# A change to a kernel

A Trainium2 kernel in Tile. Each change is traced through the code before it is run; then its result is given, and at the end why.

## The inputs

From the reference program:

~~~python
D_MODEL = 1024
BATCH = 1
SEQ = 1024
DEPTH = 1
DEC_BATCH = 8
DEC_SEQ = 1
PAST_LEN = 8192
PAGE_SIZE = 128
RMS_EPS = 1e-6
SC_DIM = D_MODEL
SC_WIDTH = 3
SSM_D_INNER = 2 * D_MODEL
SSM_HEAD_DIM = 64
SSM_HEADS = SSM_D_INNER // SSM_HEAD_DIM
SSM_STATE = 128
SSM_GROUPS = 4
SSM_CONV = 4
SSM_CHUNK = 128
SSM_CONV_DIM = SSM_D_INNER + 2 * SSM_GROUPS * SSM_STATE
MEM_LEN = 256
ATTN_HEADS = 4
ATTN_HEAD_DIM = D_MODEL // ATTN_HEADS
ATTN_DIM = ATTN_HEADS * ATTN_HEAD_DIM
N_BRANCHES = 3
FFN_HIDDEN = ((8 * D_MODEL // 3 + 255) // 256) * 256
IN_SIZES = (SC_DIM, SC_DIM, SC_DIM, SSM_D_INNER, SSM_CONV_DIM, SSM_HEADS, ATTN_DIM, N_BRANCHES * D_MODEL)
IN_COLS = sum(IN_SIZES)
kernel_name = 'hybrid_gated_conv_ssd_memattn_step'
~~~

The reference program's inputs, by name, type and shape:

~~~text
x_prompt: float32 [1, 1024, 1024]
x_sample: float32 [8, 1, 1024]
mem_prompt: float32 [1, 256, 1024]
cache_mem_k: float32 [1, 8, 256, 4, 256]
cache_mem_v: float32 [1, 8, 256, 4, 256]
state_conv: float32 [1, 8, 2, 1024]
state_ssm_conv: float32 [1, 8, 3, 3072]
state_ssm: float32 [1, 8, 32, 64, 128]
norm_mix_w: float32 [1, 1024]
w_in: float32 [1, 1024, 12320]
sc_conv_w: float32 [1, 3, 1024]
w_sc_out: float32 [1, 1024, 1024]
ssm_conv_w: float32 [1, 4, 3072]
ssm_conv_b: float32 [1, 3072]
ssm_dt_bias: float32 [1, 32]
ssm_a_log: float32 [1, 32]
ssm_d: float32 [1, 32]
ssm_norm_w: float32 [1, 2048]
w_ssm_out: float32 [1, 2048, 1024]
norm_mem_w: float32 [1, 1024]
w_mem_k: float32 [1, 1024, 1024]
w_mem_v: float32 [1, 1024, 1024]
w_attn_o: float32 [1, 1024, 1024]
w_merge_o: float32 [1, 1024, 1024]
norm_ffn_w: float32 [1, 1024]
w_ffn_gate: float32 [1, 1024, 2816]
w_ffn_up: float32 [1, 1024, 2816]
w_ffn_down: float32 [1, 2816, 1024]
norm_final_w: float32 [1024]
~~~

## The kernel

This version passes the check below. Parts that the changes do not touch are left out, as marked.

~~~python
from collections import deque
from contextlib import ExitStack, nullcontext
import concourse.bass as bass
import concourse.tile as tile
from concourse import mybir
from concourse.masks import make_identity
from concourse._compat import with_exitstack
F32 = mybir.dt.float32
F32R = mybir.dt.float32r
AF = mybir.ActivationFunctionType
ALU = mybir.AluOpType
AX = mybir.AxisListType
PSUM = bass.MemoryType.PSUM
DRAM = bass.MemoryType.DRAM
P = 128
D = 1024
T = 1024
NS = 8
TT = T + NS
NCH = 3
CW = TT // NCH
HT = TT // 2
HC = HT // 2
KD = D // P
# ... lines 25 to 32 left out
AH = 4
# ... lines 34 to 37 left out
def tile_kernel(ctx: ExitStack, tc, a, o):
    nc = tc.nc
    V, S, G, PE, SY = nc.vector, nc.scalar, nc.gpsimd, nc.tensor, nc.sync
# ... lines 41 to 45 left out
    wp = ctx.enter_context(tc.tile_pool(name="weights", bufs=3))
    ap_ = ctx.enter_context(tc.tile_pool(name="acts", bufs=12))
# ... lines 48 to 50 left out
    mm_stack = ExitStack()
    pmm = [None]
    def mm_ps(name):
        return pmm[0].tile([P, NCH, 512], F32, tag="mm", name=name)
# ... lines 55 to 57 left out
        return dp.tile(shape, F32, tag=name, name=name)
    def act_tile(part, name, dt=F32R, shape=(P, TT)):
        return ap_.tile(list(shape), dt, tag=part, name=name)
    THIRDS = ((252, 0, 260), (512, 260, 772), (1024, 772, TT))
    def flat(ps):
        return ps.rearrange("p n c -> p (n c)")[:, 252 : 252 + TT]
    def thirds(ps, x):
        f = ps.rearrange("p n c -> p (n c)")
        for at, lo, hi in THIRDS:
# ... lines 67 to 80 left out
    def rsqrt(pool, out, src, n, shape, name):
# ... lines 82 to 84 left out
        ins = S.activation(t, v, AF.Sqrt)
# ... lines 86 to 88 left out
        V.scalar_tensor_tensor(out, t, 1.5, out, op0=ALU.add, op1=ALU.mult)
# ... lines 90 to 105 left out
    loaded = {}
    def load_raw(src, name):
        raw = wp.tile([P, 1024], F32, tag="raw", name=name + "r")
        if len(src.shape) == 3:
            in_turn("raw", SY.dma_start(raw.rearrange("p (k c) -> p k c", k=src.shape[1]), src))
        else:
            in_turn("raw", SY.dma_start(raw, src))
        return raw
    class Step:
        def __init__(self, src, name, run):
            self.src, self.name, self.run = src, name, run
        def __call__(self):
            self.run()
    def run_next(*queues):
        q = [f for d in queues for f in d]
        (queues[0] or queues[-1]).popleft()
        if len(q) > 1 and isinstance(q[1], Step):
            loaded[q[1].name] = load_raw(q[1].src, q[1].name)
        q[0]()
    def weights(src, name):
        raw = loaded.pop(name, None)
        if raw is None:
            raw = load_raw(src, name)
        hi = wp.tile([P, 1024], F32R, tag="whi", name=name + "h")
        lo = wp.tile([P, 1024], F32R, tag="wlo", name=name + "l")
        in_turn("hi", S.copy(hi, raw))
        in_turn("lo", V.tensor_sub(lo, raw, f32(hi)))
        return hi, lo
    def ev_tile(name, shape=(P, TT + 4), dt=F32):
        return ev.tile(list(shape), dt, tag="ev", name=name)
    def split_act(src, name):
        hi = act_tile("ah", name + "h")
        lo = act_tile("al", name + "l")
# ... lines 139 to 151 left out
    seam, owed = [], []
    def gemm(w, acts, name, width=P, off=0):
        hi, lo = w
        ps = mm_ps(name)
        nk = len(acts)
        n = int(pace[0] + pace[1])
        pace[1] += pace[0] - n
        marks = [nk * i // n for i in range(n)]
        between = seam.pop() if seam else None
        for k, (ah, al) in enumerate(acts):
            if between is not None:
                between(k)
            if k == 1 and owed:
                owed.pop()()
            for _ in range(marks.count(k)):
                tick()
            ks = slice(k * width + off, k * width + off + P)
            for i, (wt, x) in enumerate(((hi, ah), (hi, al), (lo, ah))):
                for po, xc in thirds(ps, x):
                    PE.matmul(po, wt[:, ks], xc, start=(k == 0 and i == 0), stop=(k == nk - 1 and i == 2))
        return ps
    def wblock(w, col):
        return w[:, col : col + P].rearrange("(k p) c -> p k c", p=P)
    HS = [slice(0, HT), slice(HT, TT)]
    pst = [None]
    freed = [None]
    count = [0]
# ... lines 179 to 183 left out
    def halves_of(ps, x, at=0):
# ... lines 185 to 191 left out
    def st_split(src, name, n=1024):
# ... lines 193 to 197 left out
    def st_ps(tag, name):
        return pst[0].tile([P, 2, 512], F32, tag=tag, name=name)
    def st_prod(forms, ps, w, off, f, start):
        for kt in range(4):
# ... lines 202 to 223 left out
    def st_sums(src1, src2, nm, sums, behind=None):
# ... lines 225 to 239 left out
    def st_begin(src1, src2, nm, sums):
        raw1, raw2 = st_raw(src1, f"{nm}r1"), st_raw(src2, f"{nm}r2")
        wA = st_split(raw1, f"{nm}A")
        sa = sums(f"{nm}sa")
        V.tensor_add(sa[:, :512], raw2[:, :512], raw2[:, 512:])
        V.tensor_add(sa[:, 512:], sa[:, :512], raw1[:, :512])
        wS = st_split(sa, f"{nm}S")
        return raw1, raw2, sa, wA, wS
    def strassen(src1, src2, forms, nm, sums, outs, early=None, after_t3=None, ready=None, hook=None, add=False, begun=None, mid=None):
# ... lines 249 to 254 left out
        pa, pb = (st_ps(t, f"{nm}{t}") for t in tags[:2])
# ... lines 256 to 306 left out
        V.tensor_tensor(o22, o22, hv(pa), op=ALU.subtract)
        prod(pb, wT, 512, "B22", False)
        V.tensor_tensor(o12, o12, hv(pb), op=ALU.subtract)
# ... lines 310 to 316 left out
    def split_to(hi, lo, src, behind=None):
        S.copy(hi, src)
        with nullcontext() if behind is None else tc.issue_after(behind):
            V.tensor_sub(lo, src, f32(hi))
    xT_d = dram("xT_d", [KD, P, TT])
    sc_d = dram("sc_d", [8, P, TT])
    yb_d = dram("yb_d", [16, P, TT])
    at_d = dram("at_d", [8, P, TT])
    gt_d = dram("gt_d", [24, P, TT])
    mg_d = dram("mg_d", [KD, P, TT])
    yr_d = dram("yr_d", [KD, P, TT])
    yg_d = dram("yg_d", [KD, P, TT])
# ... lines 329 to 353 left out
    xn = [(act_tile("ah", f"xnh{k}"), act_tile("al", f"xnl{k}")) for k in range(KD)]
    xw = [act_tile(("ah", "al")[k % 2], f"xw{k}", F32) for k in range(KD)]
    with tc.tile_pool(name="p0", bufs=1) as p0, tc.tile_pool(name="pop", bufs=1, space=PSUM) as pop:
        ps_b0, ps_c0 = (
            [pop.tile([P, 512], F32, tag=f"{n}{i}", name=f"ps_{n}{i}") for i in range(3)] for n in ("B", "C")
# ... lines 359 to 376 left out
        ps = sm_ps("ps_mix")
# ... lines 378 to 381 left out
        at = 0
        for key, src, n in (
            ("mem", a["norm_mem_w"], 8),
            ("ffn", a["norm_ffn_w"], 8),
            ("ssn", a["ssm_norm_w"], 16),
            ("scw", a["sc_conv_w"], 24),
            ("scb", a["ssm_conv_b"], 24),
# ... lines 389 to 418 left out
        def part(g):
            c0, n = parts[g]
# ... lines 421 to 424 left out
        def to_xn(g, k, ps):
# ... lines 426 to 429 left out
            ins = S.copy(hi[:, c], xc)
# ... lines 431 to 437 left out
        def tokens(g, ks):
            n = parts[g][1]
            ps = ahead_.pop(0) if ahead_ else turned(g, ks)
            for i, k in enumerate(ks):
                ins = to_xn(g, k, ps[:, i * n : (i + 1) * n])
# ... lines 443 to 459 left out
        def root_of(g):
            m = len(srcs[g])
            cs = slice(2 * g, 2 * g + m)
            ins = rsqrt(p0, rst[:, cs], st[:, cs], D, [P, m], f"x{m}")
# ... lines 464 to 486 left out
        def first_products(g, k):
            c, n = part(g), parts[g][1]
            ah, al = xn[k]
# ... lines 490 to 537 left out
        for u, ps in zip(firsts, (ps_b0, ps_c0)):
# ... lines 539 to 545 left out
        for u, ps in zip(firsts, (ps_b0, ps_c0)):
# ... lines 547 to 552 left out
        ps = sm_ps(f"ps_h{nr}_{q0}")
# ... lines 554 to 568 left out
    W = 9 * HEADS
# ... lines 570 to 574 left out
        ps = sm_ps("ps_dtT")
# ... lines 576 to 583 left out
    def dt_tiles():
        mx, u, z, z2, q = (pd_.tile([P, W], F32, tag=n, name=n) for n in ("mx", "u", "z", "z2", "q"))
# ... lines 586 to 589 left out
        V.tensor_scalar(mx, x0, 0.0, None, op0=ALU.max)
        V.scalar_tensor_tensor(u, x0, -1.0, x0, op0=ALU.mult, op1=ALU.min)
        S.activation(u, u, AF.Exp)
        V.tensor_scalar(z, u, 2.0, None, op0=ALU.add)
# ... lines 594 to 599 left out
        V.scalar_tensor_tensor(q, q, 1.0, z, op0=ALU.add, op1=ALU.mult)
        V.scalar_tensor_tensor(dt_flat, q, 2.0, mx, op0=ALU.mult, op1=ALU.add)
# ... lines 602 to 608 left out
        ps = sm_ps("ps_ac")
# ... lines 610 to 624 left out
        for half in range(2):
# ... lines 626 to 642 left out
        ps = sm_ps("ps_ex")
# ... lines 644 to 673 left out
    def sc_pairs(ct):
        accs = []
        for i in (ct, ct + 1):
            o = []
            def outs(i=i, o=o):
# ... lines 679 to 681 left out
            pa = strassen(
# ... lines 683 to 694 left out
        pend.extend([steps.popleft() for _ in range(2)])
        def outs():
            o.extend([pa_["u"](f"b{ct}"), pa_["u"](f"b{ct + 1}")])
            return o[0][:, HS[0]], o[0][:, HS[1]], None, o[1][:, HS[1]]
        pa = strassen(
# ... lines 700 to 726 left out
    def xbc_pair(c1, c2, after_t3=None):
        us = []
        def outs():
            us.extend([pa_["u"](f"u{c1}"), pa_["u"](f"u{c2}")])
            return us[0][:, 3 : 3 + HT], us[0][:, 3 + HT : 3 + TT], None, us[1][:, 3 + HT : 3 + TT]
        pa = strassen(
# ... lines 733 to 739 left out
        ps = proj(C_Z + i * P, f"z{i}")
# ... lines 741 to 743 left out
    def plain_pair(col, dst, i, nm, func, hook=None, after_t3=None):
        os = []
        def outs():
            os.extend([pa_["u"](f"{nm}{i}"), pa_["u"](f"{nm}{i + 1}")])
            return os[0][:, HS[0]], os[0][:, HS[1]], None, os[1][:, HS[1]]
        pa = strassen(
# ... lines 750 to 755 left out
        ins = S.activation(os[1][:, HS[0]], pa, func, scale=-1.0).ins
# ... lines 757 to 764 left out
    def sp_tile(shape, tag, name, bufs=2, at="ssd"):
        return pool[at].tile(shape, F32, tag=tag, bufs=bufs, name=name)
    def bc_rows():
        ps = sm_ps("psbc")
# ... lines 769 to 782 left out
        samp[p] = act_tile(("ah", "al")[p % 2], f"st{p}", F32), samp["r"]
# ... lines 784 to 820 left out
        pend.extend([steps.popleft() for _ in range(n)])
        pair()
        assert not pend
    def ssd_pieces(g, xg, bcg, hold):
# ... lines 825 to 889 left out
            py = sm_ps("py" + nm)
# ... lines 891 to 900 left out
        def third(c):
# ... lines 902 to 905 left out
            if c == 0:
                s_new = sp_tile([P, 512], "s", "s" + nm, at="ssy")
                ins = V.tensor_copy(s_new, pss)
            else:
                s_new = state["next"]
                ins = V.tensor_tensor(s_new, pss, s_new, op=ALU.add)
# ... lines 912 to 936 left out
        for c in range(NCK + 1):
# ... lines 938 to 942 left out
            def p2(c=c):
                if c > 0:
                    ins = third(c - 1)
# ... lines 946 to 962 left out
        zs = act_tile(("ah", "al")[t % 2], f"zs{g}{t}", F32)
# ... lines 964 to 1013 left out
        for half in range(2):
# ... lines 1015 to 1029 left out
    def form_tiles(f, kt, mk):
        pair = [mk(part, f"{f}{kt}{part}", shape=(P, 2, HT)) for part in ("ah", "al")]
        xforms[f] += [tuple(t[:, i, :] for t in pair) for i in range(2)]
    def fx_tile(part, name, shape):
        return pfx.tile(list(shape), F32R, tag=part, name=name)
# ... lines 1035 to 1039 left out
        for kt in (k0, k0 + 1):
            split_to(*xforms[f][kt], raw(kt))
    def make_forms():
        for k0 in (0, 2):
            for kt in (k0, k0 + 1):
                b11, b12, _, _ = halves(kt)
                V.tensor_sub(b11, b12, b11)
            split_form("T1", k0, fx_tile, lambda kt: halves(kt)[0])
        for k0 in (0, 2):
            for kt in (k0, k0 + 1):
                b11, b12, _, b22 = halves(kt)
                V.tensor_sub(raw3[kt // 2][:, HS[kt % 2]], b22, b12)
                V.tensor_sub(b22, b11, b22)
            split_form("nT2", k0, fx_tile if k0 == 0 else act_tile, lambda kt: halves(kt)[3])
    def make_forms4():
        for k0 in (0, 2):
            for kt in (k0, k0 + 1):
                _, _, b21, b22 = halves(kt)
                V.scalar_tensor_tensor(b21, b22, -1.0, b21, op0=ALU.mult, op1=ALU.subtract)
            split_form("T4", k0, act_tile, lambda kt: halves(kt)[2])
    def again(rb):
        ts = []
        for kt in range(4):
            if kt % 2 == 0:
                ts.append(ev_tile(f"again{kt}"))
            b12 = ts[-1][:, HS[kt % 2]]
            SY.dma_start(b12, xT_d[kt][:, HS[1]])
            V.scalar_tensor_tensor(b12, b12, par("mix", kt), rb[:, HS[1]], op0=ALU.mult, op1=ALU.mult)
        return ts
    mem_stack = ExitStack()
    pm = mem_stack.enter_context(tc.tile_pool(name="pm", bufs=1))
    mst = pm.tile([P, 2], F32, tag="mst", name="mst")
    mrs = pm.tile([P, 2], F32, tag="mrs", name="mrs")
    mem_sb = [pm.tile([P, D], F32, tag=f"m{i}1", name=f"mem{m}") for m, i in enumerate("hl")]
    for m in range(2):
        SY.dma_start(mem_sb[m], a["mem_prompt"][0, m * P : (m + 1) * P, :])
    def mem_tiles(m):
        return tuple(pm.tile([P, KD, P], F32R, tag=f"m{i}{m}", name=f"mem{i}{m}") for i in "hl")
    memT = []
    raw3 = [pm.tile([P, TT], F32, tag=f"m{i}0", name=f"raw3{i}") for i in "hl"]
    def mem_rms():
        junk = ev_tile("mj", (P, D))
        for m in range(2):
            S.activation(junk, mem_sb[m], AF.Square, accum_out=mst[:, m : m + 1])
        rsqrt(pm, mrs, mst, D, [P, 2], "m")
# ... lines 1085 to 1087 left out
        ps = sm_ps(f"ps_mt{m}{half}")
# ... lines 1089 to 1092 left out
    def mem_split(m, half, ps):
        hi, lo = memT[m]
        for k4 in range(4):
# ... lines 1096 to 1098 left out
            V.scalar_tensor_tensor(
                lo[:, k, :], pk, par("mem", k), f32(hi)[:, k, :], op0=ALU.mult, op1=ALU.subtract
            )
    def mem_block(m):
        pss = [mem_turn(m, half) for half in range(2)]
        memT.append(mem_tiles(m))
        for half in range(2):
            mem_split(m, half, pss[half])
    pss_kv = []
    def kv_block(j, q):
        wname, oname, scr = (("w_mem_k", "mk", k_d), ("w_mem_v", "mv", v_d))[j // 2]
# ... lines 1110 to 1112 left out
        wh, wl = weights(
            a[wname][0, q * 256 : (q + 1) * 256, c].rearrange("(k p) c -> p k c", p=P), f"wkv{j}{q}"
        )
        for k2 in range(2):
            k = q * 2 + k2
            ks = slice(k2 * 512, (k2 + 1) * 512)
            for pm_, (mh, ml) in zip(pss_kv, memT):
                PE.matmul(pm_, mh[:, k, :], wh[:, ks], start=(k == 0), stop=False)
                PE.matmul(pm_, ml[:, k, :], wh[:, ks], start=False, stop=False)
                PE.matmul(pm_, mh[:, k, :], wl[:, ks], start=False, stop=(k == KD - 1))
        if q < 3:
            return
        t = ev_tile(f"kv{j}", (P, D))
# ... lines 1126 to 1131 left out
    pend.extend([dt_turn, lambda: history("state_ssm_conv", h_xc, 16, ev_tile("hist", (24, D)))])
# ... lines 1133 to 1135 left out
    pend.extend([None, lambda: mem_block(0), lambda: mem_block(1)])
    kvs = [lambda j=j, q=q: kv_block(j, q) for j in range(4) for q in range(4)]
    pend.extend(kvs[:14])
    pend.append(lambda: [f() for f in kvs[14:]])
    def plain3():
        for kt in range(4):
            split_to(*xforms["T3"][kt], raw3[kt // 2][:, HS[kt % 2]])
        xbc_conv(16, firsts[0], "B0")
        xbc_conv(20, firsts[1], "C0")
    mm_stack.close()
    mm_stack = ExitStack()
    st_stack = ExitStack()
    pst[0] = st_stack.enter_context(tc.tile_pool(name="pst1", bufs=1, space=PSUM))
# ... lines 1149 to 1151 left out
    mem_stack.close()
    dt_stack = ExitStack()
    pd_ = dt_stack.enter_context(tc.tile_pool(name="pdt", bufs=1))
    mx, u, z, z2, q, da, ach = dt_tiles()
    def wide(n):
        return pd_.tile([24, D], F32, tag="wide", bufs=2, name=n)
    pend.extend([
# ... lines 1159 to 1163 left out
    pend.extend([dt_rows, dt_sample, None])
    gate_pair(16)
    assert not pend
    dt_stack.close()
    pxa = pa_stack.enter_context(tc.tile_pool(name="pxa", bufs=1, side="right"))
# ... lines 1169 to 1173 left out
    pend.extend([None, bc_rows, None])
# ... lines 1175 to 1186 left out
    pend.append(lambda: b12s.extend(again(rb)))
    groups = [([], [], {}) for _ in range(GROUPS)]
    def load_group(g):
        xg, bcg, _ = groups[g]
        for i, part in ((16, "ah"), (20, "al")):
            t = act_tile(part, f"bc{i}{g}", F32)
            SY.dma_start(t, xs_d[i + g])
            bcg.append(t)
        for i in range(4):
            t = act_tile(("ah", "al")[i % 2], f"x{g}{i}", F32)
            for c in (slice(0, 2 * P), slice(2 * P, TT)) if g else (slice(0, TT),):
                SY.dma_start(t[:, c], xs_d[g * 4 + i][:, c])
            xg.append(t)
    def plain():
        loaded["wq0"] = load_raw(wblock(w_in, C_Q), "wq0")
        load_group(0)
        for kt in range(4):
            split_to(*xforms["T3"][kt], b12s[kt // 2][:, HS[kt % 2]])
    last_gate = gate_pair(22, plain)
    st_stack.close()
    pa_stack.close()
    ch_stack.close()
    pmm[0] = mm_stack.enter_context(tc.tile_pool(name="pmm1", bufs=2, space=PSUM))
    for name in ("ssr", "ssd", "ssy"):
        pool[name] = ssd.enter_context(tc.tile_pool(name=name, bufs=2, side="right"))
    fillers = deque()
    for i in range(8):
        fillers.extend(q_step(i))
    acts = []
    ahead = deque()
    def out_load(src, k):
        t = ev_tile(f"in0{k}")
        SY.dma_start(t[:, :TT], src[k])
        ahead.append(t)
    def out_in(src):
        acts[:] = split
        split.clear()
        for k in range(len(acts), KD):
            if not ahead:
                out_load(src, k)
            acts.append(split_act(ahead.popleft()[:, :TT], f"b0{k}"))
    def out_ahead(src):
        for k in range(2):
            out_load(src, k)
        def between(k):
            if k > 1:
                split.append(split_act(ahead.popleft()[:, :TT], f"b0{k - 2}"))
                out_load(src, k)
        seam.append(between)
    def out_part(i, m, w, src, nxt):
        nm = f"{i}{m}"
        if m == 0:
            out_in(src)
        if i != 1:
            gt = ev_tile(f"gt{nm}")
            SY.dma_start(gt[:, :TT], gt_d[(0, 8, 8)[i] + m])
# ... lines 1243 to 1249 stand in the diff
            V.tensor_mul(gt[:, :TT], flat(ps), gt[:, :TT])
            owed.append(lambda: SY.dma_start(mg_d[m], gt[:, :TT]))
        elif i == 1:
            t = ev_tile(f"yr{nm}")
            S.copy(t[:, :TT], flat(ps))
            S.dma_start(yr_d[m], t[:, :TT])
# ... lines 1256 to 1265 stand in the diff
                wblock(w, m * P), f"wo{i}{m}",
                lambda i=i, m=m, w=w, src=src, nxt=ins[i + 1][0]: out_part(i, m, w, src, nxt),
            )
            for m in range(KD)
        )
    kv_load = {}
    def kv_ahead(m):
        vv, kk = kv_load[m] = [ev_tile(f"{n}{m}", (P, D)) for n in ("vv", "kk")]
        SY.dma_start(vv, v_d[m])
        SY.dma_start(kk, k_d[m])
    for g in range(GROUPS):
        xg, bcg, hold = groups[g]
        pieces = ssd_pieces(g, xg, bcg, hold)
        if g > 0:
            pend.extend([lambda g=g: load_group(g), None])
        pend.extend(pieces[:-3])
        pend.append(lambda g=g, hold=hold: [z_load(g, t, hold) for t in range(2)])
        pend.extend(pieces[-3:])
# ... lines 1284 to 1286 left out
        pend.extend(z_pieces(g, xg, hold) + [None] + norm)
    pace[:] = len(pend) / (len(fillers) + KD + 2) + 1e-6, 0.0
    while fillers or pend:
        if len(fillers) == 1:
            out_ahead(sc_d)
        run_next(fillers, outs)
# ... lines 1293 to 1295 left out
    ssd.close()
    ph1.close()
# ... lines 1298 to 1300 left out
        ps = sm_ps(f"pcs{w}_{q}")
        PE.transpose(ps[:n, :P], tl[:, q].rearrange("p j i -> p (j i)"), ident)
        S.copy(t, ps[:n, :P])
        c = slice(q * 8 * P, (q + 1) * 8 * P)
        S.dma_start(op_[:, c].rearrange("j (i c) -> j i c", c=P), t[: pads * 8, :])
        S.dma_start(os_[:, c].rearrange("b (i c) -> b i c", c=P), t[pads * 8 :, :])
# ... lines 1307 to 1322 stand in the diff
            V.tensor_sub(vl[:, m, :], vv, f32(vh)[:, m, :])
        def kv_keys(m, half):
            kk = kv_load[m][1]
            ps = sm_ps(f"pskT{m}{half}")
            for i in range(4):
                k = half * 4 + i
                PE.transpose(ps[:, i * P : (i + 1) * P], kk[:, k * P : (k + 1) * P], ident)
            kh = kTh[:, half * 4 : half * 4 + 4, m * P : (m + 1) * P]
            S.copy(kh, b3(ps, 4))
            V.tensor_sub(kTl[:, half * 4 : half * 4 + 4, m * P : (m + 1) * P], b3(ps, 4), kh.bitcast(F32))
# ... lines 1333 to 1342 stand in the diff
            for h in range(AH):
                c = slice(h * 256, (h + 1) * 256)
                with tc.issue_after(slot[0]):
                    V.scalar_tensor_tensor(
                        kc[:, c], kc[:, c], 1.0, qbs[b][:, c], op0=ALU.mult, op1=ALU.mult,
# ... lines 1348 to 1354 stand in the diff
            for i in range(n):
                S.activation(
                    pr[:, i, :], sv[:, i, :], AF.Exp, scale=-1.0, bias=mx[:npart, i : i + 1],
                    accum_out=sm[:npart, i : i + 1],
                )
            V.reciprocal(sm[:npart, :n], sm[:npart, :n])
            for i in range(n):
                V.tensor_scalar(pr[:, i, :], pr[:, i, :], sm[:npart, i : i + 1], None, op0=ALU.mult)
            return ins.ins
        s_hold = {}
        def s_softmax():
            ps = sm_ps("pss_sc")
            for m in range(2):
                PE.transpose(
                    ps[:32, m * P : (m + 1) * P], sc_s[:, m].rearrange("p b h -> p (b h)"), ident
# ... lines 1370 to 1372 left out
            s_hold["pr"] = pr
        def s_probs():
            pr = s_hold["pr"]
            ps = sm_ps("pss_pT")
            for m in range(2):
                PE.transpose(ps[:, m * 32 : (m + 1) * 32], pr[:, 0, m * P : (m + 1) * P], ident[:32, :32])
# ... lines 1379 to 1385 stand in the diff
            vcs = [kcs.pop((b, m)) for m in range(2)]
            for m in range(2):
                for h in range(AH):
                    PE.matmul(
                        ps[32 * h : 32 * h + 32, :256], pTs[:, m, :], vcs[m][:, h * 256 : (h + 1) * 256],
# ... lines 1391 to 1394 left out
            if b + 1 < NS:
                s_values(b + 1)
            for h in range(AH):
                row = 32 * h + b * AH + h
                SY.dma_start(os_d[b : b + 1, h * 256 : (h + 1) * 256], t[row : row + 1, :])
        def s_back():
            t = ev_tile("osr", (NS, D))
            SY.dma_start(t, os_d)
            ps = sm_ps("psob")
# ... lines 1404 to 1410 stand in the diff
            qt = []
            for i in range(2):
                t = ev_tile(f"qT{h}{i}")
                SY.dma_start(t[:, :TT], q_d[2 * h + i])
                with nullcontext() if h == 0 else tc.issue_after(heads[h - 1][3]):
                    qt.append(split_act(t[:, :TT], f"q{h}{i}"))
            heads[h] = [qt, [], {}, None]
        def a_scores(h, l2):
# ... lines 1419 to 1430 left out
            pr = at.tile([P, 2, MEM], F32, tag="pr", bufs=3, name="pr" + nm)
            heads[h][2][l2] = pr
            slot[0] = softmax(pr, ps, 2, P, nm)
        def a_probs(h, l2):
            if l2 == 0:
                heads[h][1] = [(act_tile("ah", f"pTh{h}{m}"), act_tile("al", f"pTl{h}{m}")) for m in range(2)]
            pr = heads[h][2].pop(l2)
# ... lines 1438 to 1444 left out
            for m in range(2):
                ph, pl = heads[h][1][m]
                pv = ps[:, m * 256 : (m + 1) * 256]
                heads[h][3] = S.copy(ph[:, c], pv).ins
                V.tensor_sub(pl[:, c], pv, f32(ph)[:, c])
        def a_out(h, dk):
# ... lines 1451 to 1461 left out
            S.dma_start(at_d[2 * h + dk, :, :T], ot[:, :T])
        pieces = [
# ... lines 1464 to 1466 left out
        for h in range(AH):
            for l2 in range(LAG + 4):
                late = [(a_probs, h, l2 - LAG)] if l2 >= LAG else []
                pieces.append(late + ([(a_scores, h, l2)] if l2 < 4 else []))
            if h + 1 < AH:
                pieces.append([(a_load, h + 1)])
            pieces.append([(a_out, h, 0)])
# ... lines 1474 to 1479 stand in the diff
                [(s_query, b), (s_keys, b, 0)], [(s_keys, b, 1)], [(s_scores, b, 0)], [(s_scores, b, 1)]
            ):
                pieces[at_].extend(fs)
                at_ += 1
        at_ += 1
        late = [[(s_softmax,), (s_values, 0)], [], [], [(s_probs,)]]
        for b in range(NS):
            late += [[(s_out, b)], [(states[b],)] if b < 4 else []]
        late += [[], [(s_back,)]]
# ... lines 1489 to 1494 stand in the diff
        pend.extend(lambda fs=fs: run(fs) for fs in pieces)
        pace[:] = len(pend) / (len(outs) - 1.4) + 1e-6, 0.0
# ... lines 1497 to 1531 stand in the diff
        rfs[half] = out = ev_tile(f"rf{half}")
        t, r = sq[:, :HT], sq[:, HT:TT]
        pss = [sm_ps(f"psf{half}{n}")[:, :HC] for n in range(2)]
        cs = [slice(n * HC, (n + 1) * HC) for n in range(2)]
        for ps, c in zip(pss, cs):
            PE.matmul(ps, ones, sq[:, c], start=True, stop=True)
        for ps, c in zip(pss, cs):
# ... lines 1539 to 1541 left out
        for ps, c in zip(pss, cs):
            V.scalar_tensor_tensor(t[:, c], ps, EPS, t[:, c], op0=ALU.add, op1=ALU.mult)
        V.scalar_tensor_tensor(out[:, :HT], t, -3.0, r, op0=ALU.add, op1=ALU.mult)
    def normed(m, half):
        t = x2[m][:, HS[half]]
        V.scalar_tensor_tensor(t, t, par("ffn", m), rfs[half][:, :HT], op0=ALU.mult, op1=ALU.mult)
# ... lines 1548 to 1550 left out
    def form(f, kt, src, behind=None):
        if kt % 2 == 0:
            mk = fx.get(f) or (lambda part, nm: act_tile(part, nm, shape=(P, 2, HT)))
            pair = (mk("ah", f"{f}{kt}h"), mk("al", f"{f}{kt}l"))
            forms.setdefault(f, []).extend(tuple(t[:, i, :] for t in pair) for i in range(2))
        split_to(*forms[f][kt], src, behind)
    def form_first(kt):
        form("B11", kt, normed(kt, 0))
    def form_second(kt):
        form("B21", kt, normed(kt + 4, 0))
    for half in range(2):
        sq = ev_tile(f"sq{half}")
        for m in range(KD):
            xt = aux(f"xT{half}{m}")
            SY.dma_start(xt[:, :HT], xT_d[m][:, HS[half]])
            wh, wl = weights(wblock(a["w_merge_o"][0], m * P), f"wm{half}{m}")
            if half == 0:
                x2[m] = big(f"x2_{m}")
            t = x2[m][:, HS[half]]
            def merge_part(out, ns):
                for k, (ah, al) in enumerate(mg):
# ... lines 1572 to 1574 left out
                    for i, (wt, x) in enumerate(((wh, ah), (wh, al), (wl, ah))):
                        for n, po in zip(ns, out):
                            lo, hi = HALF[n]
                            PE.matmul(
                                po, wt[:, ks], x[:, half * HT + lo : half * HT + hi],
                                start=(k == 0 and i == 0), stop=(k == KD - 1 and i == 2),
                            )
            if half == 1 and m == KD - 1:
                for n, (lo, hi) in enumerate(HALF):
                    ps = sm_ps(f"pm{half}{m}{n}")[:, : hi - lo]
# ... lines 1585 to 1591 stand in the diff
                S.activation(sq[:, :HT], t, AF.Square)
            else:
                S.activation(xt[:, :HT], t, AF.Square)
                V.tensor_add(sq[:, :HT], sq[:, :HT], xt[:, :HT])
            S.dma_start(x2_d[m][:, HS[half]], t)
        if half == 0:
            pend.extend([None, None] + [lambda sq=sq: norm_half(0, sq)] + [None])
            for kt in range(4):
                pend.extend([lambda kt=kt: form_first(kt), None, lambda kt=kt: form_second(kt), None])
        else:
# ... lines 1602 to 1611 stand in the diff
    early = {}
    blocks = []
    for i, (nm, j) in enumerate(((n, j) for j in range(4) for n in "gu")):
        def keep(t, i=i, key=(nm, j)):
            if i == 0:
                early[key] = t
            else:
                early[key] = e_d[i - 1]
                S.dma_start(e_d[i - 1], t)
        blocks.append(
            (wblock(ffn[nm], j * P), f"{nm}{j}", lambda nm=nm, j=j: ev_tile(f"{nm}{j}e")[:, :TT], keep)
        )
    st_early(blocks, forms)
    for kt in range(4):
# ... lines 1626 to 1632 stand in the diff
        V.tensor_sub(t1, t1, b22)
        form("nT2", kt, t1)
    for kt in range(4):
        b12, b22 = x2[kt][:, HS[1]], x2[kt + 4][:, HS[1]]
        V.tensor_sub(b12, b22, b12)
        form("T3", kt, b12)
    g0 = (*g0, st_sums2(*g0[:3], "g0", ev_sums))
    for kt in range(4):
        form("B22", kt, x2[kt + 4][:, HS[1]])
    def last_forms():
        for kt in range(4):
            t2, b21 = x2[kt][:, HS[0]], x2[kt + 4][:, HS[0]]
            V.scalar_tensor_tensor(t2, t2, -1.0, b21, op0=ALU.mult, op1=ALU.subtract)
            form("T4", kt, t2, freed[0])
    def hidden_pair(nm, j, j2):
        o = []
        e = early.get((nm, j))
        def outs():
            if (nm, j) == ("g", 0):
                o.append(e)
            else:
                o.append(big(f"{nm}{j}o1"))
                if e is not None:
                    SY.dma_start(o[0], e)
            o.append(big(f"{nm}{j}o2"))
            return tuple(t[:, c] for t in o for c in HS)
        src = ffn[nm]
        pa = strassen(
            wblock(src, j * P), wblock(src, j2 * P), forms, f"{nm}{j}",
            ev_sums, outs, e, ready=g0 if (nm, j) == ("g", 0) else None,
            mid=last_forms if (nm, j) == ("g", 0) else None,
        )
        return o[0], o[1], pa
    PARTS = (1, 11)
    NAMES = ("B11", "T1", "nT2", "B21", "T3", "B22", "T4")
    pairs = [(0, 9)] + [(p + i, p + i + 4) for p in PARTS for i in range(4)] + [(10, 19), (20, 21)]
    hs = {}
    for n, (j, j2) in enumerate(pairs):
        s1, s2, pa = hidden_pair("g", j, j2)
        S.activation(s1, s1, AF.Silu)
        S.activation(s2[:, HS[1]], s2[:, HS[1]], AF.Silu)
        S.activation(s2[:, HS[0]], pa, AF.Silu, scale=-1.0)
        u1, u2, pa = hidden_pair("u", j, j2)
        V.tensor_mul(s1, s1, u1)
        V.tensor_mul(s2[:, HS[1]], s2[:, HS[1]], u2[:, HS[1]])
        V.scalar_tensor_tensor(s2[:, HS[0]], pa, -1.0, s2[:, HS[0]], op0=ALU.mult, op1=ALU.mult)
# ... lines 1679 to 1682 left out
        (b11, b12), (b21, b22) = ([t[:, c] for c in HS] for t in (s1, s2))
        (t1, t3_), (t2, t4) = ([t[:, c] for c in HS] for t in (u1, u2))
        V.tensor_sub(t1, b12, b11)
        V.tensor_sub(t2, t1, b22)
        V.tensor_sub(t3_, b22, b12)
        V.scalar_tensor_tensor(t4, t2, -1.0, b21, op0=ALU.mult, op1=ALU.subtract)
        for f, t in enumerate((b11, t1, t2, b21, t3_, b22, t4)):
# ... lines 1690 to 1694 left out
    def w_down(js, m2, tiles):
        nk = len(js)
        n = nk * 256
        src = a["w_ffn_down"][0, js[0] * P : (js[-1] + 1) * P, m2 * 256 : (m2 + 1) * 256]
        t = wp.tile([P, 1024], F32, tag="raw", name=f"wd{js[0]}{m2}r")
# ... lines 1700 to 1704 left out
    def hidden_forms(part, fs, names):
        for name in names:
            f = NAMES.index(name)
            for i in (0, 2):
                t = ev_tile(f"{name}{part}{i}")
                SY.dma_start(
                    t[:, :TT].rearrange("p (k c) -> p k c", k=2),
                    hf_d[f, 4 * part + i : 4 * part + i + 2].rearrange("k p c -> p k c"),
                )
                mk = fx["T4"] if name == "T4" else lambda tag, nm: act_tile(tag, nm, shape=(P, 2, HT))
                hi, lo = (mk(tag, f"{name}{part}{i}{tag}") for tag in ("ah", "al"))
                split_to(hi, lo, t[:, :TT].rearrange("p (k c) -> p k c", k=2))
                fs.setdefault(name, []).extend((hi[:, n, :], lo[:, n, :]) for n in range(2))
    def down_src(part, m):
        return tuple(
            a["w_ffn_down"][0, PARTS[part] * P : (PARTS[part] + 8) * P, (m + i) * P : (m + i + 1) * P].rearrange(
# ... lines 1721 to 1724 left out
    def down_pairs(part, fs, begun):
        for m in range(0, KD, 2):
            pa = strassen(
                *down_src(part, m), fs, f"d{part}{m}", ev_sums,
                lambda m=m: tuple(x2[m + i][:, c] for i in range(2) for c in HS), add=True,
                begun=begun if m == 0 else None,
            )
            o21 = x2[m + 1][:, HS[0]]
            V.tensor_tensor(o21, o21, pa, op=ALU.subtract)
# ... lines 1734 to 1737 left out
    for part, js in enumerate(([0], [9, 10])):
# ... lines 1739 to 1741 left out
        ws = [weights(rows[:, :, c : c + cols], f"wd{js[0]}{c}") for c in range(0, D, cols)]
        fs = {}
        hidden_forms(part, fs, NAMES[:3])
        begun = st_begin(*down_src(part, 0), f"d{part}0", ev_sums)
        tags = ("m0", "m1", "m2") if count[0] % 2 == 0 else ("m2", "m1", "m0")
        puts = []
        for m in range(KD):
            if not part:
                x2[m] = big(f"x3_{m}")
            for half in range(2):
                ps = st_ps(tags[(2 * m + half) % 3], f"pd{part}{m}{half}")
                for k, (ah, al) in enumerate(hl):
                    ks = slice(k * cols + m * P % cols, k * cols + m * P % cols + P)
                    wh, wl = ws[m * P // cols]
                    for i, (wt, x) in enumerate(((wh, ah), (wh, al), (wl, ah))):
                        for po, xc in halves_of(ps, x, half * HT):
                            PE.matmul(po, wt[:, ks], xc, start=(k == 0 and i == 0), stop=(k == len(hl) - 1 and i == 2))
                t = x2[m][:, HS[half]]
                if part:
# ... lines 1761 to 1763 left out
                else:
                    puts.append(S.copy(t, hv(ps)).ins)
        count[0] += 1
        with nullcontext() if part else tc.issue_after(puts[3]):
            hidden_forms(part, fs, NAMES[3:4])
        with nullcontext() if part else tc.issue_after(puts[7]):
            hidden_forms(part, fs, NAMES[4:])
        if not part:
            pend.extend([None] * 3 + [lambda m=m: residual(m) for m in range(KD)] + [None])
        down_pairs(part, fs, begun)
        assert not pend
    pst_stack.close()
    st_stack.close()
    pmm[0] = ctx.enter_context(tc.tile_pool(name="pmm3", bufs=2, space=PSUM))
    fin = ctx.enter_context(tc.tile_pool(name="fin", bufs=1))
# ... lines 1779 to 1782 left out
    def w_last(m2):
        wd.append(w_down(js, m2, (act_tile("ah", f"wl{m2}h"), act_tile("al", f"wl{m2}l"))))
    for m2 in range(4):
        w_last(m2)
    nw = ev_tile("nw", (P, D))
    SY.dma_start(nw, a["norm_final_w"].unsqueeze(0).to_broadcast([P, D]))
# ... lines 1789 to 1792 left out
    def out_rows(tiles, yts):
# ... lines 1794 to 1796 left out
        rsqrt(fin, rst[:, i0 : i0 + nt], ss[:, i0 : i0 + nt], D, [P, nt], f"f{i0}")
# ... lines 1798 to 1803 left out
    def finish(tiles):
        yts = []
        for i in tiles:
            n = P if i < NCK else NS
            yt = ev_tile(f"y{i}", (P, D))
# ... lines 1809 to 1816 left out
            yts.append((i, n, yt))
        out_rows(tiles, yts)
    def row_products(i, parts, hl):
        cs = slice(i * P, (i + 1) * P)
        for ps, b0, nb in parts:
            for j in range(nb):
                po = ps[:, j * 256 : (j + 1) * 256]
                wh, wl = wd[b0 + j]
                for k, (ah, al) in enumerate(hl):
                    ks = slice(k * 256, (k + 1) * 256)
                    PE.matmul(po, ah[:, cs], wh[:, ks], start=(k == 0), stop=False, skip_group_check=True)
                    PE.matmul(po, ah[:, cs], wl[:, ks], start=False, stop=False, skip_group_check=True)
# ... lines 1829 to 1864 left out
        V.scalar_tensor_tensor(r, s_, 1.5, r, op0=ALU.add, op1=ALU.mult)
# ... lines 1866 to 1872 left out
    for n3, (c0, c1, tiles) in enumerate(
        ((5 * P, TT, (5, 6, 7, 8)), (0, 384, (0, 1, 2)))
    ):
# ... lines 1876 to 1905 left out
def kernel(**inputs):
# ... lines 1907 to 1912 left out
    arrays, ins, outs = {}, {}, {}
    for name in _INS:
        x = _np.ascontiguousarray(inputs[name])
        arrays[f"in_{name}_dram"] = x
        ins[name] = nc.dram_tensor(f"in_{name}_dram", x.shape, _mybir.dt.from_np(x.dtype), kind="ExternalInput").ap()
    for name, shape in _OUTS:
        outs[name] = nc.dram_tensor(f"out_{name}_dram", shape, F32, kind="ExternalOutput").ap()
# ... lines 1920 to 1923 left out
~~~

## The check

Each version is built for the chip and then run in the instruction-level simulator with its race detector on. The run must end, and the outputs must be finite and agree with the reference within bounds. A version can fail by a data race, a semaphore race, a deadlock, NaN or inf, wrong values, a read of memory that it has not written, or a refusal by the build. The simulator fills memory that was never written with NaN and refuses most reads of bytes that still belong to an earlier tile. Tile gives a tile its slot at its first write; tiles of one tag take their slots in the order in which the code first writes them, while other ready work may be reordered; a deadlock over slots is found when the kernel is built.

## Change 1, to the kernel above

~~~diff
--- before.py
+++ after.py
@@ -1243,7 +1243,9 @@
         if i == 2:
             t = ev_tile(f"yr{nm}")
             SY.dma_start(t[:, :TT], yr_d[m])
-        if m == KD - 1:
+            mt = ev_tile(f"mt{nm}")
+            SY.dma_start(mt[:, :TT], mg_d[m])
+        if m == KD - 1 and nxt is not None:
             out_ahead(nxt)
         ps = gemm(weights(wblock(w, m * P), f"wo{nm}"), acts, f"po{nm}")
         if i == 0:
@@ -1256,10 +1258,11 @@
         else:
             V.tensor_tensor(t[:, :TT], flat(ps), t[:, :TT], op=ALU.add)
             V.tensor_mul(t[:, :TT], t[:, :TT], gt[:, :TT])
+            V.tensor_add(t[:, :TT], t[:, :TT], mt[:, :TT])
             owed.append(lambda: SY.dma_start(yg_d[m], t[:, :TT]))
     split = []
     outs = deque()
-    ins = ((sc_d, a["w_sc_out"][0]), (yb_d, a["w_ssm_out"][0, 0:D]), (yb_d[8:16], a["w_ssm_out"][0, D : 2 * D]), (at_d, None))
+    ins = ((sc_d, a["w_sc_out"][0]), (yb_d, a["w_ssm_out"][0, 0:D]), (yb_d[8:16], a["w_ssm_out"][0, D : 2 * D]), (None, None))
     for i, (src, w) in enumerate(ins[:3]):
         outs.extend(
             Step(
@@ -1307,16 +1310,28 @@
     states = [lambda: conv_state(tail_sc, 0, 10, o["p_conv"][0, 0], o["s_conv"][0, :, 1, :], 2)]
     for q in range(3):
         states.append(lambda q=q: conv_state(tail_xc, q, 11, o["p_xconv"][0, 0], o["s_xconv"][0, :, 2, :], 3))
-    att_stack = ExitStack()
+    att_stack, ats_stack = ExitStack(), ExitStack()
+    ats = ats_stack.enter_context(tc.tile_pool(name="ats", bufs=2, side="right"))
     at = att_stack.enter_context(tc.tile_pool(name="att", bufs=2))
+    ph2 = []
+    def big(name):
+        return ph2[0].tile([P, TT], F32, tag="big", bufs=8, name=name)
+    raw8, aforms = [], {}
+    def aform(f, kt, src):
+        if kt % 2 == 0:
+            mk = afx.get(f) or (lambda part, nm: act_tile(part, nm, shape=(P, 2, HT)))
+            pair = [mk(part, f"a{f}{kt}{part}") for part in ("ah", "al")]
+            aforms.setdefault(f, []).extend(tuple(t[:, i, :] for t in pair) for i in range(2))
+        split_to(*aforms[f][kt], src)
+    afx = {}
     if True:
         kTh = at.tile([P, KD, MEM], F32R, tag="kTh", bufs=1, name="kTh")
         kTl = at.tile([P, KD, MEM], F32R, tag="kTl", bufs=1, name="kTl")
         vh = at.tile([P, 2, D], F32R, tag="vh", bufs=1, name="vh")
         vl = at.tile([P, 2, D], F32R, tag="vl", bufs=1, name="vl")
-        o_s = at.tile([P, 8, NS], F32, tag="o_s", bufs=1, name="o_s")
-        sc_s = at.tile([P, 2, NS, AH], F32, tag="sc_s", bufs=1, name="sc_s")
-        pTs = at.tile([P, 2, NS * AH], F32, tag="pTs", bufs=1, name="pTs")
+        o_s = ats.tile([P, 8, NS], F32, tag="o_s", bufs=1, name="o_s")
+        sc_s = ats.tile([P, 2, NS, AH], F32, tag="sc_s", bufs=1, name="sc_s")
+        pTs = ats.tile([P, 2, NS * AH], F32, tag="pTs", bufs=1, name="pTs")
         def kv_values(m):
             vv = kv_load[m][0]
             S.copy(vh[:, m, :], vv)
@@ -1333,10 +1348,10 @@
         qbs = {}
         kcs = {}
         def s_query(b):
-            qbs[b] = at.tile([P, D], F32, tag="qb", bufs=1, name=f"qb{b}")
+            qbs[b] = ats.tile([P, D], F32, tag="qb", bufs=1, name=f"qb{b}")
             SY.dma_start(qbs[b], qs_d[b : b + 1, :].to_broadcast([P, D]))
         def s_keys(b, m):
-            kcs[b, m] = at.tile([P, D], F32, tag="kc", name=f"kc{b}{m}")
+            kcs[b, m] = ats.tile([P, D], F32, tag="kc", name=f"kc{b}{m}")
             SY.dma_start(kcs[b, m], a["cache_mem_k"][0, b, m * P : (m + 1) * P].rearrange("m h d -> m (h d)"))
         def s_scores(b, m):
             kc = kcs.pop((b, m))
@@ -1348,7 +1363,7 @@
                         accum_out=sc_s[:, m, b, h : h + 1],
                     )
         def softmax(pr, src, n, npart, name):
-            mxs = at.tile([P, 4], F32, tag="mx", name="mx" + name)
+            mxs = ats.tile([P, 4], F32, tag="mx", name="mx" + name)
             mx, sm = mxs[:, :2], mxs[:, 2:]
             sv = b3(src, n)
             ins = V.tensor_reduce(mx[:npart, :n], sv, axis=AX.X, op=ALU.min)
@@ -1379,7 +1394,7 @@
             V.tensor_copy(pTs.rearrange("p m c -> p (m c)"), ps[:, :64])
         def s_values(b):
             for m in range(2):
-                kcs[b, m] = at.tile([P, D], F32, tag="kc", name=f"vc{b}{m}")
+                kcs[b, m] = ats.tile([P, D], F32, tag="kc", name=f"vc{b}{m}")
                 SY.dma_start(kcs[b, m], a["cache_mem_v"][0, b, m * P : (m + 1) * P].rearrange("m h d -> m (h d)"))
         def s_out(b):
             ps = sm_ps(f"pso{b}")
@@ -1404,7 +1419,8 @@
             for i in range(8):
                 PE.transpose(ps[:, i * NS : (i + 1) * NS], t[:, i * P : (i + 1) * P], ident[:NS, :NS])
             V.tensor_copy(o_s.rearrange("p t b -> p (t b)"), ps[:, :64])
-            SY.dma_start(at_d[:, :, T:TT].rearrange("t p b -> p t b"), o_s)
+            for kt in range(KD):
+                G.tensor_copy(raw8[kt][:, T:TT], o_s[:, kt, :])
         heads = {}
         slot = [None]
         def a_load(h):
@@ -1474,6 +1490,13 @@
             pieces.append([(a_out, h, 1)])
             if h == 1:
                 pieces.extend([[], [], [], []])
+        def heads_done():
+            att_stack.close()
+            ph2.append(ctx.enter_context(tc.tile_pool(name="ph2", bufs=1)))
+            for kt in range(KD):
+                raw8.append(big(f"at{kt}"))
+                SY.dma_start(raw8[kt][:, :T], at_d[kt, :, :T])
+        ended = len(pieces)
         at_ = 2
         for b in range(NS):
             for fs in (
@@ -1489,6 +1512,11 @@
         pieces.extend([] for _ in range(at_ + len(late) - len(pieces)))
         for i, fs in enumerate(late):
             pieces[at_ + i].extend(fs)
+        pieces[ended].append((heads_done,))
+        for kt in range(4):
+            pieces[ended + 2 + kt].append((lambda kt: aform("B11", kt, raw8[kt][:, HS[0]]), kt))
+        for kt in range(4):
+            pieces[ended + 6 + kt].append((lambda kt: aform("B21", kt, raw8[kt + 4][:, HS[0]]), kt))
         def run(fs):
             for f, *args in fs:
                 f(*args)
@@ -1497,35 +1525,67 @@
         while pend:
             run_next(outs)
         pace[:] = 3, 0.0
-        att_stack.close()
-        ph2 = ctx.enter_context(tc.tile_pool(name="ph2", bufs=1))
+        ats_stack.close()
         assert not pend
-        outs.append(Step(wblock(a["w_attn_o"][0], 0), "wo30", None))
+        for kt in range(4):
+            b11, b12 = (raw8[kt][:, c] for c in HS)
+            V.tensor_sub(b11, b12, b11)
+            aform("T1", kt, b11)
         while len(outs) > 1:
             run_next(outs)
-    def big(name):
-        return ph2.tile([P, TT], F32, tag="big", bufs=8, name=name)
+        for kt in range(4):
+            t1, b22 = raw8[kt][:, HS[0]], raw8[kt + 4][:, HS[1]]
+            V.tensor_sub(t1, t1, b22)
+            aform("nT2", kt, t1)
+        run_next(outs)
+    mm_stack.close()
+    fxo_stack = ExitStack()
+    fxo = fxo_stack.enter_context(tc.tile_pool(name="fxo", bufs=2))
+    afx["T4"] = lambda part, nm: fxo.tile([P, 2, HT], F32R, tag=part, name=nm)
+    pst_stack = ExitStack()
+    pst[0] = pst_stack.enter_context(tc.tile_pool(name="pst", bufs=1, space=PSUM))
+    ev_sums = lambda n: ev_tile(n, (P, 1024))
+    wa = [wblock(a["w_attn_o"][0], m * P) for m in range(KD)]
+    begun = st_begin(wa[0], wa[1], "ao0", ev_sums)
+    for kt in range(4):
+        b12, b22 = raw8[kt][:, HS[1]], raw8[kt + 4][:, HS[1]]
+        V.tensor_sub(b12, b22, b12)
+        aform("T3", kt, b12)
+    for kt in range(4):
+        aform("B22", kt, raw8[kt + 4][:, HS[1]])
+    for kt in range(4):
+        t2, b21 = raw8[kt][:, HS[0]], raw8[kt + 4][:, HS[0]]
+        V.scalar_tensor_tensor(t2, t2, -1.0, b21, op0=ALU.mult, op1=ALU.subtract)
+        aform("T4", kt, t2)
     merged = []
-    out_in(at_d)
-    for m in range(KD):
-        w = weights(wblock(a["w_attn_o"][0], m * P), f"wo3{m}")
-        if m + 1 < KD:
-            loaded[f"wo3{m + 1}"] = load_raw(wblock(a["w_attn_o"][0], (m + 1) * P), f"wo3{m + 1}")
-        merged.append(big(f"mg{m}"))
-        SY.dma_start(merged[m], mg_d[m])
-        yg = ev_tile(f"yg{m}")
-        SY.dma_start(yg[:, :TT], yg_d[m])
-        gt = ev_tile(f"gt3{m}")
-        SY.dma_start(gt[:, :TT], gt_d[16 + m])
-        ps = gemm(w, acts, f"po3{m}")
-        V.tensor_add(merged[m], merged[m], yg[:, :TT])
-        V.tensor_mul(gt[:, :TT], flat(ps), gt[:, :TT])
-        V.tensor_add(merged[m], merged[m], gt[:, :TT])
+    for m in range(0, KD, 2):
+        oo = [ev_tile(f"ao{m}{i}")[:, :TT] if m == 0 else big(f"mg{m + i}") for i in range(2)]
+        gts, ygs = [], []
+        def fetch():
+            for i in range(2):
+                gts.append(ev_tile(f"gt3{m + i}")[:, :TT])
+                SY.dma_start(gts[i], gt_d[16 + m + i])
+                ygs.append(ev_tile(f"yg{m + i}")[:, :TT])
+                SY.dma_start(ygs[i], yg_d[m + i])
+        pa = strassen(
+            wa[m], wa[m + 1], aforms, f"ao{m}", ev_sums, lambda: tuple(t[:, c] for t in oo for c in HS),
+            begun=begun if m == 0 else None, mid=fetch,
+        )
+        merged += oo if m else [big(f"mg{i}") for i in range(2)]
+        V.tensor_mul(oo[0], oo[0], gts[0])
+        V.tensor_add(merged[m], oo[0], ygs[0])
+        c1, c0 = HS[1], HS[0]
+        V.tensor_mul(oo[1][:, c1], oo[1][:, c1], gts[1][:, c1])
+        V.tensor_add(merged[m + 1][:, c1], oo[1][:, c1], ygs[1][:, c1])
+        V.scalar_tensor_tensor(oo[1][:, c0], pa, -1.0, gts[1][:, c0], op0=ALU.mult, op1=ALU.mult)
+        V.tensor_add(merged[m + 1][:, c0], oo[1][:, c0], ygs[1][:, c0])
+    fxo_stack.close()
     aux_stack = ExitStack()
     auxp = aux_stack.enter_context(tc.tile_pool(name="aux", bufs=3))
     def aux(name):
         return auxp.tile([P, TT], F32, tag="aux", name=name)
     mg = [split_act(merged[m], f"mgs{m}") for m in range(KD)]
+    turn_ = deque(("m0", "m1", "m2") if count[0] % 2 else ("m2", "m1", "m0"))
     x2 = [None] * KD
     rfs = [None, None]
     def norm_half(half, sq):
@@ -1585,7 +1645,8 @@
                     merge_part([ps], (n,))
                     V.tensor_tensor(t[:, lo:hi], ps, xt[:, lo:hi], op=ALU.add)
             else:
-                ps = mm_ps(f"pm{half}{m}")
+                ps = st_ps(turn_[0], f"pm{half}{m}")
+                turn_.rotate(-1)
                 merge_part([hv(ps)[:, lo:hi] for lo, hi in HALF], (0, 1))
                 V.tensor_tensor(t, hv(ps), xt[:, :HT], op=ALU.add)
             if m == 0:
@@ -1602,10 +1663,7 @@
             flush()
             norm_half(1, sq)
     aux_stack.close()
-    mm_stack.close()
     st_stack = ExitStack()
-    pst_stack = ExitStack()
-    pst[0] = pst_stack.enter_context(tc.tile_pool(name="pst", bufs=1, space=PSUM))
     pfx = st_stack.enter_context(tc.tile_pool(name="fx", bufs=2))
     fx["T4"] = lambda part, nm: pfx.tile([P, 2, HT], F32R, tag=part, name=nm)
     ffn = {"g": a["w_ffn_gate"][0], "u": a["w_ffn_up"][0]}
@@ -1626,7 +1684,6 @@
         b12, b11 = normed(kt, 1), x2[kt][:, HS[0]]
         V.tensor_sub(b11, b12, b11)
         form("T1", kt, b11)
-    ev_sums = lambda n: ev_tile(n, (P, 1024))
     g0 = st_sums(wblock(ffn["g"], 0), wblock(ffn["g"], 9 * P), "g0", ev_sums)
     for kt in range(4):
         t1, b22 = x2[kt][:, HS[0]], normed(kt + 4, 1)
~~~

### Trace

1. The hunks in order.
 - `out_part`: for i == 2 a new "ev" tile `mt` is filled from `mg_d[m]`, and `out_ahead` is skipped when `nxt` is None.
 - `out_part` tail: `mt` is added to `t`; `ins[3]` becomes `(None, None)`.
 - Attention pools: new right-side pool `ats`, plus `big`, `raw8`, `aforms`, `aform`. `o_s`, `sc_s`, `pTs`, `qb`, `kc` and `mx` move to `ats`.
 - `s_back`: GpSimd copies into `raw8[kt][:, T:TT]` replace the DMA into `at_d`.
 - `heads_done` closes `att`, opens `ph2` and loads `raw8`. Form pieces are placed at `ended + 2` to `ended + 9`.
 - After the drain: T1 and nT2 forms, and the last `run_next(outs)`. The dummy step and eight attention `gemm` calls go.
 - `mm_stack` closes earlier; `fxo` and `pst` open; four `strassen` calls make `merged`.
 - The merge projection takes `st_ps` tiles with rotating tags; later duplicate definitions go.

2. The algebra of `out_part`. For i == 0, `gt = flat(ps) * gt` goes to `mg_d[m]`. For i == 2, `t = (ps + yr) * gt`, then `V.tensor_add(t, t, mt)`. So `yg_d[m]` carries the sum of both branches. The attention part computes `oo[0] * gts[0] + ygs[0]`, which equals the old `mg + yg + gate * attn`. For `oo[1]` half 0, `pa * -1.0 * gts` matches the negated return of `strassen`, as in the printed `scale=-1.0` uses. `mg_d[m]` is stored during i = 0 and i = 1: m = 0 is stored at k == 1 of the next gemm, and m = 7 at k == 1 of the first i = 1 gemm. All of these precede the i = 2 loads. This closes.

3. Attention columns. Heads write `at_d[..., :T]`, and `heads_done` reads only `at_d[kt, :, :T]`. Columns T:TT of `raw8` come from `s_back`. B11 and B21 use `HS[0]`, columns 0:516, which are all loaded. T1, T3, nT2 and B22 touch 516:1032, and T1 starts after pend drains, hence after `s_back`. The GpSimd copy goes SBUF to SBUF, so the PSUM ban does not touch it. This closes.

4. Piece indices. `at_` runs from 2 over 8 * 4 pieces to 34, then 35. `late` has 4 + 16 + 2 = 22 entries, so the list reaches 57. `ended` depends on `LAG` and on lines left out. Whether `ended + 9` stays within 57, and whether `s_softmax` draws a tile from the closed `att`, rest on unseen lines. No fault is shown.

5. Pool nesting and space. `att` is on the left and `ats` on the right, so closing `att` first keeps each side last-in, first-out. `ph2` takes 8 * 1032 * 4 = 33024 B. The printed part of `att` was 16384 for `kTh` and `kTl`, 16384 for `vh` and `vl`, and 6144 for `pr`, which is 38912 B. `ph2` fits where `att` was. `fxo` takes 2 tags * 2 * 4128 = 16512 B, the same as the later `fx` beside `ph2`, and closes before `aux`. PSUM: two 3-bank `mm` tiles leave, and three 2-bank tags enter, 6 banks each. This closes.

6. "ah" and "al" slots, 12 each. During i = 2 there are eight `acts`; B11 and B21 take 2 each, which makes 12. Could T1 hang? Its first write waits for an `acts` tile whose last reader is the final gemm. That gemm needs no new act tile, since `nxt` is None there and `out_ahead` is skipped, and ready work may pass the waiting copy. After it, eight slots come free: T1 2, nT2 2, T3 2, B22 2, exactly eight. T4 lives in `fxo`. The `mgs` splits follow the last `strassen`. No cycle.

7. "big" slots, 8. `raw8` holds all eight. For m == 0 the outputs are "ev" tiles, and `mg0` and `mg1` are first written after that `strassen`, by when `raw8` has had its last reader in T4. The tiles `mg2` to `mg7` follow, and `x2` waits on the `mgs` splits. This closes.

8. "ev" slots. At m == 0 `oo` holds two and `fetch` takes four. If the sixth waits, `oo[0]`, `gts[0]` and `ygs[0]` are consumed first and make room, provided `strassen` takes no "ev" tile after `mid`. The pool's `bufs` and that order are left out, so no verdict comes from here.

9. `run_next` counts. The pace is `len(pend) / (len(outs) - 1.4)`, so pend drains with one step left. `while len(outs) > 1` is then idle or short, and the final `run_next(outs)` has its step: i = 2, m = 7. This closes.

10. The removed gemms and what went with them. Who issues the store of `yg_d[7]`? The store is deferred: `owed.append(lambda: SY.dma_start(yg_d[m], t[:, :TT]))`. The printed consumer is in `gemm`: `if k == 1 and owed: owed.pop()()`. Trips for i = 2:
 - m = 0: its gemm pops the debt left by earlier work, if there is one, then appends `yg_d[0]`.
 - m = 3: pops `yg_d[2]`, appends `yg_d[3]`.
 - m = 7: pops `yg_d[6]` at k == 1, and after the gemm appends `yg_d[7]`.

 In the version before, the next gemm was `po30`, and its k == 1 popped `yg_d[7]`. That call is deleted.

11. Does anything later pop it? After the last `run_next(outs)`, `mm_stack.close()` ends the pool `mm_ps` draws on. The merge projection uses `merge_part`, whose printed lines issue matmuls directly, and the attention output uses `strassen`. `flush()` stands with pend work, but its body is left out. Even a pop there would come too late, because it is called after half 1 of the merge. The middle of `strassen` is left out; its printed lines and parameters never name `owed`, and the old flow needed no pop in it. On the printed lines the store is never issued.

12. Who reads those bytes? In the last trip, m = 6, `fetch` runs with i = 1: `SY.dma_start(ygs[i], yg_d[m + i])`, which is `yg_d[7]`, a [128, 1032] slab. No earlier instruction wrote that slab. `yg_d[0]` to `yg_d[6]` were written, so the tensor as a whole is known to Tile; no wait would be missing, because no store to that slab exists. The simulator's fill for the slab is NaN. Read as that fill, `V.tensor_add(merged[7][:, c1], oo[1][:, c1], ygs[1][:, c1])` and the matching c0 add would make all of `merged[7]` NaN. `mg[7]` would then enter every merge product at k = 7, so every x2 would be NaN.

13. The rotating tags of the merge. `turn_` has three tags in turn, each with one slot, and matches the parity scheme used for the down products. Any wait is for a finished evacuation. This closes.

14. Weighing. The lost last deferred store is certain on every schedule, unless `strassen`'s hidden lines pop `owed`. Step 8 is only possible. The forecast is NaN spreading from the unwritten slab `yg_d[7]`; a report naming the unwritten read itself is the near alternative.

Verdict before the run: it produces NaN or inf (chance of passing: 7 in 100).

### Result

The version produced NaN or inf.

~~~text
NonfiniteError: yg_d_91 has 132096 nan elements, 100%
~~~

## Trying a fix

Steps 10 to 12 found this fault. The message's 132096 elements of `yg_d_91` are 128 * 1032, exactly one slab, which fits `yg_d[7]`. The debt outlives its last printed collector, so one `owed.pop()()` after the final `run_next(outs)` must issue that store.

~~~diff
--- before.py
+++ after.py
@@ -1539,4 +1539,5 @@
             aform("nT2", kt, t1)
         run_next(outs)
+        owed.pop()()
     mm_stack.close()
     fxo_stack = ExitStack()
~~~

The final `out_part` leaves exactly one debt, so the pop finds an entry and stores `t` into `yg_d[7]` before `fetch` reads it; Tile orders that read after the store. The new risk is that this "ev" tile stays live until its DMA ends, and later loads on the same queue stand behind it. Nothing the store needs comes from those loads, so a deadlock is unlikely. Wrong values that the NaN hid remain possible in the attention forms. Chance of passing: 87 in 100.

The patched version passed the check.

The run confirms that issuing the queued store before `fetch` ends the NaN, with no second fault that the check reports; the patched version was not run on a chip. The patch cures the fault: it supplies the missing instruction. It gives up no part of the change. The "ev" tile `t` is now held until its DMA ends. The printed lines show no other queue left undrained.

## Why change 1 failed

The deciding rule comes from the code: a deferred instruction exists in the built kernel only if something calls it. Each store that `out_part` puts in `owed` needs a later call that pops it, which on the printed lines only `gemm` does; before the change, `gemm(w, acts, f"po3{m}")` with m = 0 did so for the last one.

A chip would be harmed too (not run): without the store, `ygs[1]` would hold whatever DRAM held and enter `merged[7]`.

The trace in hindsight. The forecast was right, and steps 10 to 12 decided it. Step 13 is false in one clause: `turn_` does not match the parity scheme of the down products. It takes `("m0", "m1", "m2")` when `count[0]` is odd, while the down products take that order when it is even. The verdict does not depend on it. The message names `yg_d_91` itself, so it bears out the unwritten slab of step 12 and does not show the spread to `merged[7]`. Step 11 rested on the hidden middle of `strassen`; the result and the one-line repair settle that it does not pop this debt in time. Steps 4 and 8 left `LAG`, the `att` tiles and the "ev" slot count open; the pass of the patched version closes them for the simulator.

To carry over. When a change removes calls that drain a queue of deferred instructions, run the last trips by hand and check that the final queued one is still issued, before anything that depends on it.
